# A change to a kernel

A Trainium2 kernel in raw Bass. Each change is traced through the code before it is run; then its result is given, and at the end why.

## The inputs

From the reference program:

~~~python
D_MODEL = 1024
BATCH = 1
SEQ = 1024
DEPTH = 2
DEC_BATCH = 8
DEC_SEQ = 4
PAST_LEN = 2048
PAGE_SIZE = 128
N_EVEN = (DEPTH + 1) // 2
N_ODD = DEPTH // 2
W_CONV = D_MODEL // 2
CONV_WIDTH = 31
N_HEADS = 8
HEAD_DIM = 64
KV_HEADS = 2
GROUP = N_HEADS // KV_HEADS
W_ATTN = N_HEADS * HEAD_DIM
KV_W = 2 * KV_HEADS * HEAD_DIM
CMP_STRIDE = 16
CMP_BLOCK = 2 * CMP_STRIDE
SEL_BLOCK = 64
N_SEL = 16
WINDOW = 512
Q_BLOCK = 128
W_POOL = D_MODEL
POOL_WINDOWS = (2, 4, 8, 16)
N_POOL_GROUPS = 4
POOL_GROUP_W = W_POOL // N_POOL_GROUPS
POOL_MAX = 16
LN_EPS = 1e-5
NEG_INF = -1e30
SEL_FORCE = 1e9
DEEPNORM_ALPHA = (2 * DEPTH) ** 0.25
DEEPNORM_BETA = (8 * DEPTH) ** -0.25
EVEN_SPLITS = (W_CONV, W_CONV, W_CONV, W_ATTN, KV_W, KV_W, KV_W, 3 * N_HEADS, W_ATTN)
E_IN = 3 * W_CONV + 2 * W_ATTN + 3 * KV_W + 3 * N_HEADS
kernel_name = 'hybrid_conv_nsa_pool_decoder_step'
~~~

The reference program's inputs, by name, type and shape:

~~~text
x_prompt: float32 [1, 1024, 1024]
x_sample: float32 [8, 4, 1024]
cache_kv_cmp: float32 [1, 160, 128, 2, 2, 64]
cache_kv_sel: float32 [1, 160, 128, 2, 2, 64]
state_win_kv: float32 [1, 8, 512, 2, 2, 64]
state_conv: float32 [1, 8, 30, 512]
state_pool: float32 [1, 8, 15, 1024]
page_table: int32 [8, 16]
w_in_even: float32 [1, 1024, 3352]
w_cmp: float32 [1, 32, 2, 2, 64]
conv_w: float32 [1, 31, 512]
conv_b: float32 [1, 512]
conv_ln_g: float32 [1, 512]
conv_ln_b: float32 [1, 512]
w_out_even: float32 [1, 1024, 1024]
w_in_odd: float32 [1, 1024, 2048]
w_pool_grp: float32 [1, 4, 256, 256]
pool_scale: float32 [1, 1024]
w_out_odd: float32 [1, 1024, 1024]
ln_g: float32 [2, 1024]
ln_b: float32 [2, 1024]
~~~

## The kernel

This version passes the check below. Parts that the changes do not touch are left out, as marked.

~~~python
from contextlib import ExitStack
import numpy as np
import concourse.bass as bass
from concourse import mybir
F32 = mybir.dt.float32
F32R = mybir.dt.float32r
BF16 = mybir.dt.bfloat16
I32 = mybir.dt.int32
ALU = mybir.AluOpType
ACT = mybir.ActivationFunctionType
AX = mybir.AxisListType.X
P = 128
D = 1024
SEQ = 1024
DB, DS = 8, 4
NSAMP = DB * DS
T = SEQ + NSAMP
CH = T // 3
KT = D // P
NTT = SEQ // P + 1
WC = 512
CW = 31
HD = 64
GROUP = 4
PAST, PAGE = 2048, 128
NPG = PAST // PAGE
CSTR = 16
NCP = SEQ // CSTR - 1
NCS = (PAST + DS) // CSTR - 1
SELB = 64
NBLK = PAST // SELB
NFREE = NBLK - 2
# ... lines 33 to 46 left out
M_KV, M_Q, M_AG, M_G, M_BG = 8, 14, 18, 22, 23
# ... lines 48 to 54 left out
def tok(tt):
    return slice(tt * P, min(tt * P + P, T))
def ntok(tt):
    return min(P, T - tt * P)
def program(nc, x_prompt, x_sample, cache_kv_cmp, cache_kv_sel, state_win_kv, state_conv, state_pool, page_table,
# ... lines 60 to 63 left out
    with ctx:
        ctx.enter_context(nc.allow_non_contiguous_dma("small rows and relayouts"))
        base = (nc.sbuf_base + 31) // 32 * 32
        arena = ctx.enter_context(nc.sbuf_tensor("arena", [P, (206016 + 6368) // 4], F32))
        def at(name, shape, dt, off):
            return nc.alloc_sbuf_tensor_at(name, shape, dt, offset=base + off)
# ... lines 70 to 74 left out
        PS = ctx.enter_context(nc.psum_tensor("PS", [P, 8, 512], F32))
        XH = at("XH", [P, KT, T], F32R, 0)
        XL = at("XL", [P, KT, T], F32R, 33792)
# ... lines 78 to 84 left out
        WRAW = at("WRAW", [P, 2, KT, P], F32, 164832)
        WH = at("WH", [P, 2, KT, P], F32R, 173024)
        WL = at("WL", [P, 2, KT, P], F32R, 181216)
        SIG = at("SIG", [P, T], F32, 189408)
# ... lines 89 to 92 left out
        XIN = [at(f"XIN{i}", [P, D], F32, o) for i, o in enumerate(
# ... lines 94 to 99 left out
        def const(name, shape, dt=F32):
            n = int(np.prod(shape[1:])) * (2 if dt == BF16 else 4)
            t = at(name, shape, dt, cur[0])
            cur[0] += (n + 31) // 32 * 32
            return t
        ident = const("ident", [P, P])
        mask_cmp = const("mask_cmp", [P, 120], BF16)
        meanm = const("meanm", [P, P])
        SM = const("SM", [P, 208])
        ULAST_AT = cur[0]
        ULAST = const("ULAST", [P, 4, 62])
        idxf = const("idxf", [P, 56])
        idx = const("idx", [P, 50], I32)
        GTOK_AT = cur[0]
        GTOK = const("GTOK", [P, NTT, 24])
        KCT = const("KCT", [P, 2, 64])
        STAT = const("STAT", [P, 48])
        EPSC = const("EPSC", [P, 1])
        assert cur[0] <= 206016 + 6368, cur[0]
        VC = at("VC", [64, P], F32, ULAST_AT)
        CWT = SM[:, 0:136].rearrange("p (i k) -> p i k", i=4)
        WCT = SM[:, 136:200].rearrange("p (x j) -> p x j", x=2)
        PSC = SM[:, 200:208]
        (s_const, s_rows, s_pt, s_stc, s_idx, s_small, s_smalle, s_xt, s_xh, s_xl) = sems(
            "s_const", "s_rows", "s_pt", "s_stc", "s_idx", "s_small", "s_smalle", "s_xt", "s_xh", "s_xl")
        s_xin = sems(*[f"s_xin{i}" for i in range(NTT)])
# ... lines 126 to 128 left out
        (s_wh, s_wl, s_mm, s_ev, s_u, s_cv, s_conv) = sems(
            "s_wh", "s_wl", "s_mm", "s_ev", "s_u", "s_cv", "s_conv")
        (s_tmt, s_tma, s_tmv, s_gt, s_gtok, s_ut, s_ue, s_kct, s_vct, s_vc, s_mean, s_yc, s_sq, s_sqr, s_yn, s_ys,
         s_ya, s_ah, s_al) = sems(
            "s_tmt", "s_tma", "s_tmv", "s_gt", "s_gtok", "s_ut", "s_ue", "s_kct", "s_vct", "s_vc", "s_mean", "s_yc", "s_sq",
            "s_sqr", "s_yn", "s_ys", "s_ya", "s_ah", "s_al")
        (s_dve, s_pool, s_out, s_gd) = sems("s_dve", "s_pool", "s_out", "s_gd")
        outs = [0]
        xp_rows = x_prompt[0]
        xs_rows = x_sample.rearrange("b t d -> (b t) d")
        w_in = w_in_even[0].rearrange("(k p) e -> p k e", p=P)
        cmp_quarters = cache_kv_cmp[0].rearrange("n (c h j) x g d -> (n c h) (j x g d)", c=8, h=4)
        sel_quarters = cache_kv_sel[0].rearrange("n (c h j) x g d -> (n c h) (j x g d)", c=8, h=4)
        UROW = at("UROW", [32, 2, 512], F32, 202304)
        G = at("G", [24, T], F32, 97152)
        KVROW = at("KVROW", [P, SEQ // P, 512], F32, 84480)
        KWROW = at("KWROW", [P, 4, P], F32, 189408)
        SROW = at("SROW", [NSAMP, 512], F32, 191456)
        KCTS = at("KCTS", [P, DB, P], F32, 101376)
        VCN = at("VCN", [P, DB, P], F32, 105600)
        SMP = at("SMP", [P, 2, DS, DB], F32, GTOK_AT)
        NSQ = 5
        SQ = at("SQ", [P, NSQ, CH], F32, 136256)
        RSTD = at("RSTD", [P, 3, CH], F32, 136256 + NSQ * CH * 4)
        LN_BANK = ((6, 7, 6), (7, 6, 7))
        TM = at("TM", [P, NTT, 768], F32, 164832)
        def values_copied(eng):
            eng.wait_ge(s_tma, 3)
            eng.wait_ge(s_tmv, 2)
# ... lines 158 to 160 left out
        def x_rows(tt):
            return xp_rows[tok(tt), :] if tt < NTT - 1 else xs_rows
        def mm_cols(m):
# ... lines 164 to 171 left out
            if m < M_G:
                return [(O_AG + (m - M_AG) * P, P)]
            if m == M_G:
# ... lines 175 to 186 left out
        def sp_program(sp):
# ... lines 188 to 190 left out
            for m in range(2, NM + 1):
                sp.wait_ge(s_wl, m - 1)
# ... lines 193 to 215 left out
            sp.wait_ge(s_gtok, 1)
            for t in range(DS):
                sp.dma_start(gate_dram[:, :, t, :], GTOK[t:NSAMP:DS, 8, :].rearrange("p (g c) -> p g c", c=3)).then_inc(s_gd, 16)
# ... lines 219 to 233 left out
        def load_w(sp, m):
            at_col = 0
            for c, n in mm_cols(m):
                sp.dma_start(WRAW[:, m % 2, :, at_col:at_col + n], w_in[:, :, c:c + n]).then_inc(s_raw[m % 2], 16)
                at_col += n
        def low(eng, m):
            n = width(m)
            eng.wait_ge(s_wh, m + 1)
            eng.tensor_tensor(WL[:, m % 2, :, 0:n], WRAW[:, m % 2, :, 0:n], WH[:, m % 2, :, 0:n].bitcast(F32),
                              ALU.subtract).then_inc(s_wl, 1)
        def pool_program(po):
            k = [0]
            def link(ins):
                k[0] += 1
                ins.then_inc(s_pool, 1)
                po.wait_ge(s_pool, k[0])
            link(po.memset(ident[:, :], 0.0))
            po.affine_select(out=ident[:, :], in_=ident[:, :], compare_op=ALU.not_equal, fill=1.0, base=0,
                             pattern=[[-1, P]], channel_multiplier=1).then_inc(s_const, 1)
            for r in range(8):
                po.dma_start(idx[r::8, 0:8], page_table.rearrange("b n -> n b")).then_inc(s_pt, 16)
            link(po.iota(idx[:, 48:49], pattern=[[0, 1]], base=0, channel_multiplier=1))
            po.memset(meanm[:, :], 1.0 / WC).then_inc(s_const, 1)
            link(po.memset(mask_cmp[:, :], 0.0))
            link(po.affine_select(out=mask_cmp[:, :], in_=mask_cmp[:, :], compare_op=ALU.is_ge, fill=NEG,
                                  base=CSTR * 56 - 2 * CSTR + 1, pattern=[[-CSTR, 120]], channel_multiplier=1))
# ... lines 260 to 271 left out
            def glu(i):
# ... lines 273 to 275 left out
                link(po.tensor_tensor(us, us, SIG[:, SEQ:T].rearrange("p (b t) -> p b t", b=DB), ALU.mult))
                po.tensor_copy(ULAST[:, i, 0:CW - 1], U[:, i, SEQ:UW])
                po.tensor_copy(ULAST[:, i, CW - 1:].rearrange("p (b t) -> p b t", b=DB), us).then_inc(s_u, 1)
            for m in range(1, LOW_DVE[0]):
                if m in (3, 5, 7, 9):
                    glu(m // 2 - 1)
                low(po, m)
                if m < 8:
                    gather(m)
            for m in range(LOW_DVE[1], NM + 1):
                po.wait_ge(s_wl, m)
                low(po, m)
            pool_masks(po, link)
            for i in range(4):
                po.wait_ge(s_ys, i + 1)
                po.tensor_tensor(Y[:, i, :], Y[:, i, :], AG[i][:, :], ALU.mult).then_inc(s_ya, 1)
            po.wait_ge(s_ya, 4)
            pool_late(po, link)
        def act_program(act):
            load_w(act, 0)
            act.dma_start(ROWS[0:CW, :], conv_w[0]).then_inc(s_rows, 16)
            for r, v in enumerate((conv_b, conv_ln_g, conv_ln_b)):
# ... lines 298 to 300 left out
            def high(m):
# ... lines 302 to 305 left out
                act.activation(WH[:, m % 2, :, 0:n], WRAW[:, m % 2, :, 0:n], ACT.Copy).then_inc(s_wh, 1)
            for tt in range(NTT):
                for hf in range(2):
                    act.wait_ge(s_xt, 2 * tt + hf + 1)
                    act.activation(XH[:, 4 * hf:4 * hf + 4, tok(tt)],
                                   PS[:, 3 + 2 * (tt % 2) + hf, :].rearrange("p (k t) -> p k t", k=4)[:, :, 0:ntok(tt)],
                                   ACT.Copy).then_inc(s_xh, 1)
# ... lines 313 to 317 left out
            def evac(m):
                b0 = 3 * (m % 2)
                three = PS[:, b0:b0 + 3, 0:CH]
                act.wait_ge(s_mm, m + 1)
                if m < M_KV and m % 2 == 0:
                    i = m // 2
                    act.activation(U[:, i, CW - 1:CW - 1 + 2 * CH].rearrange("p (a c) -> p a c", a=2),
                                   PS[:, b0:b0 + 2, 0:CH], ACT.Copy)
                    act.activation(U[:, i, CW - 1 + 2 * CH:UW], PS[:, b0 + 2, 0:SEQ - 2 * CH], ACT.Copy)
                    act.activation(samples(U[:, i, UW:])[:, :, CW - 1:US],
                                   PS[:, b0 + 2, SEQ - 2 * CH:CH].rearrange("p (b t) -> p b t", b=DB),
                                   ACT.Copy).then_inc(s_ev, 1)
                    return
                if m < M_KV:
                    out, f = SIG[:, :], ACT.Sigmoid
                    if m >= 3:
                        act.wait_ge(s_u, m // 2)
                elif m < M_Q:
                    out, f = KV[:, m - M_KV, :], ACT.Copy
                elif m < M_AG:
                    act.wait_ge(s_kct, 2)
                    act.wait_ge(s_cs, 1)
                    out, f = Q[:, m - M_Q, :], ACT.Copy
                elif m < M_G:
                    i = m - M_AG
                    if i < 2:
                        act.wait_ge(s_conv, i + 1)
                    else:
                        act.wait_ge(s_u, 4)
                        act.wait_ge(s_past, 2)
                        act.wait_ge(s_kcts, 1)
                    out, f = AG[i][:, :], ACT.Silu
                elif m == M_G:
                    act.wait_ge(s_rowst, 32)
                    out, f = G[:, :], ACT.Sigmoid
                    three = PS[0:24, b0:b0 + 3, 0:CH]
                else:
                    out, f = BG[:, m - M_BG, :], ACT.Silu
                act.activation(out.rearrange("p (a c) -> p a c", a=3), three, f).then_inc(s_ev, 1)
            def square(n):
                c, i = n // 4, n % 4
                act.wait_ge(s_yc, c + 1)
                if n >= NSQ:
                    act.wait_ge(s_sqr, n - NSQ + 1)
                act.activation(SQ[:, n % NSQ, :], Y[:, i, c * CH:c * CH + CH], ACT.Square).then_inc(s_sq, 1)
            def deviation(c):
                act.wait_ge(s_sqr, 4 * c + 4)
                act.activation(RSTD[:, c, :], PS[:, LN_BANK[1][c], 0:CH], ACT.Sqrt, bias=EPSC[:, :]).then_inc(s_stdc, 1)
            def rows_out(m):
                for n in (2 * (m - 14), 2 * (m - 14) + 1):
                    act.wait_ge(s_rowt, n + 1)
                    if n < 8:
                        ins = act.activation(KVROW[:, n, :], PS[:, 6 + n % 2, :], ACT.Copy)
                    elif n == 8:
                        ins = act.activation(KWROW[:, :, :], PS[:, 6, :].rearrange("p (t c) -> p t c", t=4), ACT.Copy)
                    else:
                        ins = act.activation(SROW[:, :], PS[0:NSAMP, 7, :], ACT.Copy)
                    ins.then_inc(s_rowc, 1)
            def past(a):
                act.wait_ge(s_past, a + 1)
                act.activation(VCN[0:NCS, 4 * a:4 * a + 4, :], PS[0:NCS, 7 - a, :].rearrange("p (b n) -> p b n", b=4), ACT.Copy)\
                    .then_inc(s_vcn, 1)
            for m in range(NM + 1):
# ... lines 381 to 390 left out
                elif m == 19:
                    act.activation(KCTS[:, :, :], ACC[:, 0, :, :], ACT.Copy).then_inc(s_kcts, 1)
                    past(0)
                    past(1)
                elif m == 20:
                    act.wait_ge(s_ut, 1)
                    act.activation(UROW[0:CW - 1, 0, :], PS[0:CW - 1, 6, :], ACT.Copy).then_inc(s_ue, 1)
                    act.activation(UROW[:, 1, :], PS[0:NSAMP, 7, :], ACT.Copy).then_inc(s_ue, 1)
                elif m == 21:
                    act.wait_ge(s_vct, 1)
                    act.activation(VC[0:NCP, :], PS[0:NCP, 6, 0:P], ACT.Copy).then_inc(s_vc, 1)
                elif m == 23:
                    act.wait_ge(s_gt, 1)
                    act.activation(GTOK[:, 0:8, :], PS[:, 7, 0:192].rearrange("p (t g) -> p t g", g=24), ACT.Copy)
                    act.activation(GTOK[0:NSAMP, 8, :], PS[0:NSAMP, 7, 192:216], ACT.Copy).then_inc(s_gtok, 1)
                    for n in range(NSQ):
                        square(n)
                elif m == 24:
                    for n in range(NSQ, 9):
                        square(n)
                    deviation(0)
                    for n in range(9, 12):
                        square(n)
# ... lines 414 to 420 left out
            for n in (0, 2):
                act.wait_ge(s_tmt, n + 1)
                act.activation(*value_rows(n), ACT.Copy).then_inc(s_tma, 1)
            act.wait_ge(s_tmt, 5)
            act.activation(TM[0:NSAMP, 8, 384:768], PS[0:NSAMP, 7, 0:384], ACT.Copy).then_inc(s_tma, 1)
            act_late(act)
        def dve_program(v):
            k = [0]
            def link(ins):
                k[0] += 1
                ins.then_inc(s_dve, 1)
                v.wait_ge(s_dve, k[0])
            v.sem_inc(s_ev, 2)
# ... lines 434 to 436 left out
            def low_x(tt):
                for hf in range(2):
                    v.wait_ge(s_xh, 2 * tt + hf + 1)
                    v.tensor_tensor(XL[:, 4 * hf:4 * hf + 4, tok(tt)],
                                    PS[:, 3 + 2 * (tt % 2) + hf, :].rearrange("p (k t) -> p k t", k=4)[:, :, 0:ntok(tt)],
                                    XHf[:, 4 * hf:4 * hf + 4, tok(tt)], ALU.subtract).then_inc(s_xl, 1)
# ... lines 443 to 469 left out
            def compress_half(p, x, w):
# ... lines 471 to 477 left out
                rows = PS[:, 6 + x, :].rearrange("p (b n) -> p b n", b=4)[:, :, w:w + NCS]
# ... lines 479 to 496 left out
            def conv_samples():
# ... lines 498 to 513 left out
                v.sem_inc(s_cs, 1)
            TAPS = [(pair, t, i) for pair in range(2) for t in range(1, CW) for i in (2 * pair, 2 * pair + 1)]
            done = [0]
            def taps(n):
                for c in range(done[0], min(done[0] + n, len(TAPS))):
# ... lines 519 to 526 left out
                    if done[0] % (2 * (CW - 1)) == 0:
                        v.wait_ge(s_cv, done[0])
                        v.sem_inc(s_conv, 2)
            def low_next(m):
                if LOW_DVE[0] <= m < LOW_DVE[1]:
                    v.wait_ge(s_wl, m)
# ... lines 533 to 550 left out
            for c in range(3):
                v.wait_ge(s_mean, c + 1)
                cols = slice(c * CH, c * CH + CH)
# ... lines 554 to 556 left out
            for c in range(3):
                cols = slice(c * CH, c * CH + CH)
                v.wait_ge(s_stdc, c + 1)
                link(v.reciprocal(RSTD[:, c, :], RSTD[:, c, :]))
                for i in range(4):
                    v.tensor_tensor(Y[:, i, cols], Y[:, i, cols], RSTD[:, c, :], ALU.mult).then_inc(s_yn, 1)
# ... lines 563 to 566 left out
        def pe_program(pe):
            pe.wait_ge(s_const, 1)
            def turn_small():
                pe.wait_ge(s_rows, 16 * 6)
                for i in range(4):
                    pe.transpose(PS[:, 7, 34 * i:34 * i + 34], ROWS[:, i * P:i * P + P], ident[0:34, 0:34])
                for x in range(2):
                    pe.transpose(PS[:, 7, 136 + 32 * x:168 + 32 * x], WCR[:, x * P:x * P + P], ident[0:32, 0:32])
                pe.transpose(PS[:, 7, 200:208], PSR[:, :], ident[0:8, 0:8]).then_inc(s_small, 1)
            def turn_x(tt):
                n = ntok(tt)
                pe.wait_ge(s_xin[tt], 16)
                for hf in range(2):
                    if tt >= 2:
                        pe.wait_ge(s_xl, 2 * (tt - 2) + hf + 1)
                    for j in range(4):
                        ins = pe.transpose(PS[:, 3 + 2 * (tt % 2) + hf, j * P:j * P + n],
                                           XIN[tt][0:n, (4 * hf + j) * P:(4 * hf + j + 1) * P], ident[0:n, 0:n])
                    ins.then_inc(s_xt, 1)
            def compress(p, x):
# ... lines 587 to 591 left out
                if j == 0:
                    pe.wait_ge(s_xc[load % 2], 64 * (load // 2 + 1))
                for b in range(4):
                    ins = pe.transpose(PS[:, 6 + x, b * P:b * P + P],
                                       XC[:, load % 2, b, 256 * j + P * x:256 * j + P * x + P], ident[:, :])
                ins.then_inc(s_cpt, 1)
            def block(m, kk, cs=range(3), halves=()):
                slot, mcols = m % 2, width(m)
                for n, (w, x) in enumerate(((WH, XH), (WH, XL), (WL, XH))):
                    for step, p, side in halves:
                        if step == 3 * kk + n:
                            compress(p, side)
                    for c in cs:
                        ins = pe.matmul(PS[0:mcols, 3 * slot + c, 0:CH], w[:, slot, kk, 0:mcols], x[:, kk, c * CH:(c + 1) * CH],
                                        start=(kk == 0 and n == 0), stop=(kk == KT - 1 and n == 2))
                return ins
            def first(c, kks):
                pe.wait_ge(s_xl, 6 * c + 6)
                if c == 0:
                    pe.wait_ge(s_wl, 1)
# ... lines 612 to 627 left out
            for a in range(2):
                if a == 0:
                    pe.wait_ge(s_xl, 16)
                for i in range(4):
                    ins = pe.transpose(PS[:, 6 + a, 120 * i:120 * i + 120], STC[:, a, i * P:i * P + P], ident[0:120, 0:120])
                ins.then_inc(s_small, 1)
            first(2, range(KT)).then_inc(s_mm, 1)
            pe.wait_ge(s_const, 2)
# ... lines 636 to 653 left out
            def one(m, between=()):
                pe.wait_ge(s_wl, m + 1)
# ... lines 656 to 664 left out
            def turn_rows(n):
                if n >= 2:
                    pe.wait_ge(s_rowc, n - 1)
                for x in range(4):
# ... lines 669 to 674 left out
                    ins = pe.transpose(out, src, ident[:, :])
                ins.then_inc(s_rowt, 1)
            def turn_past(a):
                for b in range(4):
                    ins = pe.transpose(PS[0:NCS, 7 - a, b * P:b * P + P], ACC[:, 1, 4 * a + b, 0:NCS], ident[:, :])
# ... lines 680 to 696 left out
            for i in range(4):
                pe.transpose(PS[0:CW - 1, 6, i * P:i * P + P], ULAST[:, i, 0:CW - 1], ident[:, :])
                ins = pe.transpose(PS[0:NSAMP, 7, i * P:i * P + P], ULAST[:, i, CW - 1:], ident[:, :])
            ins.then_inc(s_ut, 1)
            one(21)
            pe.wait_ge(s_ue, 2)
            pe.wait_ge(s_kct, 2)
            pe.transpose(PS[0:NCP, 6, 0:P], KCT[:, 1, 0:NCP], ident[:, :]).then_inc(s_vct, 1)
            one(M_G)
            one(23)
            pe.wait_ge(s_ev, 2 + M_G + 1)
            for tt in range(NTT):
                n = ntok(tt)
                ins = pe.transpose(PS[0:n, 7, 24 * tt:24 * tt + 24], G[:, tok(tt)], ident[0:24, 0:24])
            ins.then_inc(s_gt, 1)
            pe.wait_ge(s_vc, 1)
            pe.wait_ge(s_conv, 4)
            mean(0)
            pe.wait_ge(s_gtok, 1)
            one(24, ((2, mean, 1), (5, mean, 2)))
            variance(0)
# ... lines 718 to 720 left out
            for n in range(5):
                if n == 4:
                    pe.wait_ge(s_stdc, 3)
                    for j, x in enumerate((3, 4, 5)):
                        ins = pe.transpose(PS[0:NSAMP, 7, j * P:j * P + P], KV[:, x, SEQ:T], ident[:, :])
                else:
                    if n == 3:
                        pe.wait_ge(s_stdc, 2)
                    for t in range(2):
                        for a in range(2):
                            ins = pe.transpose(PS[:, 3 + n, (2 * t + a) * P:(2 * t + a) * P + P], KV[:, 3 + 2 * a, tok(2 * n + t)],
                                               ident[:, :])
                ins.then_inc(s_tmt, 1)
            pe_late(pe)
        (s_sc, s_nm, s_exp, s_rc, s_scl, s_tpt, s_pted, s_ptea, s_pv, s_om, s_oh, s_ol) = sems(
            "s_sc", "s_nm", "s_exp", "s_rc", "s_scl", "s_tpt", "s_pted", "s_ptea", "s_pv", "s_om", "s_oh", "s_ol")
# ... lines 737 to 739 left out
        PT = [at(f"PT{i}", [P, 512], F32, o) for i, o in enumerate((61952, 64000, 123520))]
# ... lines 741 to 743 left out
        CMPB, SELBR, WINB = 0, 1, 2
        UNITS = [(qt, gp, br) for qt in (3, 2, 1, 0, 4, 5, 6, 7) for gp in range(2) for br in (SELBR, WINB, CMPB)]
# ... lines 746 to 792 left out
        def probs(u, x, k0, n):
            return {SELBR: PRS, WINB: PRW, CMPB: PRC}[UNITS[u][2]][:, x, k0:k0 + n]
# ... lines 795 to 813 left out
        unit_last_turn = {u: t for t, (u, i) in enumerate(TURNS)}
        PV_PARTS = 6
        todo = {e: {} for e in ("PE", "DVE", "ACT", "POOL")}
        def step(engine, kind, what, ns, *after):
            todo[engine].setdefault(kind, []).append((what, ns, [x for x in after if x]))
        for p in range(NP):
            u, n = p // 2, nkeys(p // 2)
            step("PE", "S", ("S", p), 120 + 1.8 * n, *{("E", w // 2, w % 2) for w in row_waits[2 * p:2 * p + 2] if w >= 0})
            for h in range(2):
                step("DVE", "M", ("M", p, h), 110 + 1.06 * n, ("S", p))
                step("ACT", "E", ("E", p, h), 250 + 0.84 * n, ("M", p, h), ("T", unit_last_turn[u - 3]) if u >= 3 else None)
            step("DVE", "R", ("R", p), 170 if UNITS[u][2] != CMPB else 450, ("E", p, 1))
            step("POOL", "C", ("C", p), 660 + 1.7 * n, ("R", p))
        for t, (u, i) in enumerate(TURNS):
            step("PE", "T", ("T", t), 520, ("C", 2 * u), ("C", 2 * u + 1), ("P", t - 2) if t >= 2 else None)
            step("PE", "V", ("V", t), 550, ("P", t), ("O", u // 3 - 1) if u % 3 == 0 and i == 0 and u else None)
        for n in range(NO):
            step("DVE", "O", ("O", n), 420, ("V", unit_last_turn[3 * n + 2]))
        step("DVE", "Q", ("queries",), 1800)
        for i in range(4):
            step("POOL", "A", ("cast", i), 1030)
            step("DVE", "H", ("H", i), 1250, ("cast", i))
        RANK_LAG = 1000
        BANK7 = []
        bank7 = [None]
        def fill(x, ns, *after):
            step("PE", "X", x, ns, bank7[0], *after)
            if x[0] != "pv" or x[2] == PV_PARTS - 1:
                BANK7.append(x)
        def take(engine, x, ns, *after):
            step(engine, "X", ("take", x), ns, x, *after)
            bank7[0] = ("take", x)
        fill(("csc",), 1200, ("queries",))
        step("DVE", "X", ("cmax",), 800, ("csc",))
        step("ACT", "X", ("cexp",), 750, ("cmax",))
        bank7[0] = ("cexp",)
        step("DVE", "X", ("cnorm",), 800, ("cexp",))
        fill(("gs",), 800, ("cnorm",))
        take("DVE", ("gs",), 1400)
        fill(("pct",), 400, ("take", ("gs",)))
        take("ACT", ("pct",), 450)
        step("POOL", "X", ("gather", 0, 0), 5000)
        step("POOL", "X", ("prep",), 3300)
        step("POOL", "X", ("gather", 0, 1), 5000, ("H", 3))
        step("DVE", "X", ("prep2",), 1000, ("prep",))
# ... lines 859 to 905 left out
        for kk in range(4):
            step("ACT", "W", ("woh", kk), 1060, ("S", NP - 1), ("late", ("pv", 1, 4 if kk > 1 else 0), 6000))
            step("DVE" if kk % 2 else "POOL", "W", ("wol", kk), 1100 if kk % 2 else 2700, ("woh", kk))
        for tt in range(2):
# ... lines 910 to 944 left out
        def scores_of(p, h):
            u, b0 = p // 2, row_bank[2 * p + h]
# ... lines 947 to 957 left out
        def pe_attention(pe):
            def values(t, u, i):
# ... lines 960 to 965 left out
                for h in range(2):
                    hb = HD * h
                    v, rows = {SELBR: (TM[:, kt, 384 + hb:384 + hb + HD], P), WINB: (TM[:, kt, 640 + hb:640 + hb + HD], P),
# ... lines 969 to 975 left out
            def sample(x):
# ... lines 977 to 1007 left out
                elif x[0] in ("sc", "scw"):
                    bank7_free(x)
                    b0 = 4 * x[1] + (2 * x[2] if x[0] == "scw" else 0)
# ... lines 1011 to 1065 left out
                elif x[0] == "ot":
                    bank7_free(x)
                    pe.transpose(PS[:, 7, 0:P], OS[:, x[1], :], ident[:, :]).then_inc(s_xf, 1)
            pe.wait_ge(s_ev, 2 + NM + 1)
            values_from = next(p for p in range(NP) if max(row_bank[2 * p:2 * p + 2]) + banks_each(p // 2) > 3)
            for ev in order["PE"]:
                if ev == ("S", values_from):
                    values_copied(pe)
                if ev[0] == "S":
# ... lines 1075 to 1079 left out
                    for b in range(0, nk, 512):
                        w = min(512, nk - b)
                        for h in range(2):
# ... lines 1083 to 1086 left out
                            ins = pe.matmul(PS[:, row_bank[j] + b // 512, 0:w], Q[hb:hb + HD, g, tok(qt)],
# ... lines 1088 to 1090 left out
                elif ev[0] == "T":
                    t = ev[1]
                    u, i = TURNS[t]
                    pe.wait_ge(s_scl, 4 * u + 4)
                    cols = NCP if UNITS[u][2] == CMPB else P
                    if t >= 2:
                        pe.wait_ge(*evac_count(t - 2))
                    for h in range(2):
                        for gl in range(2):
                            c = 256 * h + P * gl
                            ins = pe.transpose(PS[0:cols, 4 + t % 2, c:c + P], probs(u, 2 * gl + h, i * P, cols), ident[:, :])
                    ins.then_inc(s_tpt, 1)
                elif ev[0] == "V":
                    values(ev[1], *TURNS[ev[1]])
                elif ev[0] == "Y":
                    pe.wait_ge(s_exp, 2 * NP)
                    pe_out_part(pe, 0, ev[1], range(FIRST_KK))
                else:
                    sample(ev)
        def evacuate_turn(eng, copy, t, sem):
            u = TURNS[t][0]
            eng.wait_ge(s_tpt, t + 1)
            if t >= 3:
                eng.wait_ge(s_pv, t - 2)
            rows = NCP if UNITS[u][2] == CMPB else P
            copy(PT[t % 3][0:rows, :], PS[0:rows, 4 + t % 2, :]).then_inc(sem, 1)
        def act_attention(act):
            copy = lambda o, i: act.activation(o, i, ACT.Copy)
            def exponential(p, h):
                u, c = p // 2, stat(p, h)
                if u >= 3 and h == 0:
                    act.wait_ge(s_tpt, unit_last_turn[u - 3] + 1)
                act.wait_ge(s_nm, 2 * p + h + 1)
                act.activation(probs(u, 2 * (p % 2) + h, 0, nkeys(u)), scores_of(p, h), ACT.Exp, bias=NMX[:, c:c + 1],
                               scale=-1.0, accum_out=DEN[:, c:c + 1]).then_inc(s_exp, 1)
            def sample(x):
# ... lines 1127 to 1131 left out
                elif x[0] == "sexp":
                    _, a, k = x
                    act.wait_ge(s_snm, a + 1)
                    half = (PAST + NSAMP) // 2
                    t, i, total = ((SS[:, 0:half], 2, EDN[:, 2:3]), (SS[:, half:], 2, EDN2[:, :]), (SW[:, :], 3, EDN[:, 3:4]))[k]
                    act.activation(t, t, ACT.Exp, bias=ENM[:, i:i + 1], scale=-1.0, accum_out=total).then_inc(s_eex, 1)
                elif x[0] == "take" and x[1][0] in ("pct", "kt", "pt"):
                    x = x[1]
                    act.wait_ge(s_xf, bank7_filled(x))
                    if x[0] == "pct":
                        ins = copy(PTC[:, :, :], PS[:, 7, 0:2 * P].rearrange("p (a r) -> p a r", a=2))
                    elif x[0] == "kt":
                        act.wait_ge(s_rank, 2)
                        ins = copy(KTS[x[1] % 4][:, :], PS[:, 7, :])
                    elif x[2] < 4:
                        ins = copy(turned(4 * x[2], 4), PS[:, 7, :].rearrange("p (j r) -> p j r", j=4))
# ... lines 1148 to 1164 left out
        def dve_attention(v, link):
# ... lines 1166 to 1175 left out
            def sample(x):
# ... lines 1177 to 1228 left out
                elif x[0] == "take":
# ... lines 1230 to 1246 left out
                    elif x[0] == "new":
                        lowest(SS[:, PAST:], PS[:, 7, 0:NSAMP], NEWM[:, a, :], LOW[:, 4:5])
                        lowest(SW[:, WIN:], PS[:, 7, NSAMP:2 * NSAMP], NEWM[:, a, :], LOW[:, 6:7]).then_inc(s_xe, 1)
# ... lines 1250 to 1257 left out
            for ev in order["DVE"]:
# ... lines 1259 to 1272 left out
                elif ev[0] == "H":
                    i = ev[1]
                    v.wait_ge(s_ah, i + 1)
                    v.tensor_tensor(XL[:, i, :], Y[:, i, :], XHf[:, i, :], ALU.subtract).then_inc(s_al, 1)
# ... lines 1277 to 1287 left out
            v.sem_inc(s_done_attn, 1)
        (s_masks,) = sems("s_masks")
        def pool_masks(po, link):
            po.wait_ge(s_urow, 16 * (1 + DB))
            link(po.memset(MASKC[:, :], 0.0))
            link(po.affine_select(out=MASKC[:, SEQ - P:SEQ], in_=MASKC[:, SEQ - P:SEQ], compare_op=ALU.is_ge, fill=NEG, base=0,
                                  pattern=[[-1, P]], channel_multiplier=1))
            link(po.memset(MASKW[:, :], 0.0))
            link(po.affine_select(out=MASKW[:, 0:P], in_=MASKW[:, 0:P], compare_op=ALU.is_ge, fill=NEG, base=-1,
                                  pattern=[[1, P]], channel_multiplier=-1))
            link(po.affine_select(out=MASKW[:, WIN:WIN + P], in_=MASKW[:, WIN:WIN + P], compare_op=ALU.is_ge, fill=NEG, base=0,
                                  pattern=[[-1, P]], channel_multiplier=1))
            po.sem_inc(s_masks, 1)
            po.wait_ge(s_vrow, 48)
            link(po.memset(GSM[:, :], 0.0))
            for g in range(GROUP):
                link(po.affine_select(out=GSM[:, :].rearrange("p (a g t) -> p a g t", g=GROUP, t=DS),
                                      in_=GSM[:, :].rearrange("p (a g t) -> p a g t", g=GROUP, t=DS),
                                      compare_op=ALU.not_equal, fill=1.0, base=-DS * g,
                                      pattern=[[-16, 8], [0, GROUP], [-1, DS]], channel_multiplier=1))
            po.sem_inc(s_masks, 1)
        def pool_attention(po, link):
# ... lines 1310 to 1316 left out
            for ev in order["POOL"]:
# ... lines 1318 to 1349 left out
                elif ev[0] == "cast":
# ... lines 1351 to 1353 left out
                    po.tensor_copy(XH[:, i, :], Y[:, i, :]).then_inc(s_ah, 1)
# ... lines 1355 to 1387 left out
        def pool_prep(po, link):
# ... lines 1389 to 1393 left out
            link(po.affine_select(out=new, in_=new, compare_op=ALU.is_ge, fill=NEG, base=0,
                                  pattern=[[P, 2], [-32, DB], [0, DS]], channel_multiplier=1))
            po.affine_select(out=new, in_=new, compare_op=ALU.is_ge, fill=NEG, base=31,
                             pattern=[[-P, 2], [32, DB], [0, DS]], channel_multiplier=-1).then_inc(s_prep, 1)
            link(po.memset(LT[:, :, :], 1.0))
            po.affine_select(out=LT[:, :, :], in_=LT[:, :, :], compare_op=ALU.is_ge, fill=0.0, base=-1,
                             pattern=[[1, NFREE], [-1, NFREE]], channel_multiplier=0).then_inc(s_prep, 1)
        def act_join(act):
            act.wait_ge(s_done_attn, 1)
            for tt in range(NTT):
                act.activation(XH[:, 4:8, tok(tt)], BG[:, :, tok(tt)], ACT.Copy).then_inc(s_oh, 1)
            act.wait_ge(s_ol, NTT)
            act_out_weights(act, 0, range(4, KT))
        def dve_join(v):
            def low(tt):
                v.wait_ge(s_oh, tt + 1)
                v.tensor_tensor(XL[:, 4:8, tok(tt)], BG[:, :, tok(tt)], XHf[:, 4:8, tok(tt)], ALU.subtract).then_inc(s_ol, 1)
# ... lines 1411 to 1417 left out
        TILES = (0, 1, 2, 3, 4, 5, 8, 6, 7)
# ... lines 1419 to 1431 left out
        def wait_out(eng, layer, name, value):
            eng.wait_ge(OUT[name], value + (LEFT[name] if layer else 0))
        def wait_wol(eng, layer, kk):
            if layer:
                wait_out(eng, 1, "wol", kk + 1)
            else:
                eng.wait_ge(OUT[("wol", "wod")[kk % 2]], kk // 2 + 1)
# ... lines 1439 to 1443 left out
        def sp_out_loads(sp, layer):
            s = OUT
            def rows():
# ... lines 1447 to 1502 left out
        def act_out_weights(act, layer, kks=range(KT)):
            s = OUT
            for kk in kks:
# ... lines 1506 to 1509 left out
                act.activation(WOH[:, kk, :], raw_out(layer, kk), ACT.Copy).then_inc(s["woh"], 1)
        def dve_out_weight(v, kk):
            wait_out(v, 0, "woh", kk + 1)
            v.tensor_tensor(WOL[:, kk, :], raw_out(0, kk), WOH[:, kk, :].bitcast(F32), ALU.subtract).then_inc(OUT["wod"], 1)
# ... lines 1514 to 1516 left out
        def pool_out_samples(po, layer):
            po.wait_ge(*((s_ml, KT) if layer else (s_ol, NTT)))
            po.memset(XS[:, :, 0:NSAMP].bitcast(F32), 0.0).then_inc(OUT["xs"], 1)
            for i, x in enumerate((XH, XL)):
                po.tensor_copy(XS[:, :, NSAMP * (i + 1):NSAMP * (i + 2)], x[:, :, SEQ:T]).then_inc(OUT["xs"], 1)
        def pool_out_weight(po, layer, kk):
# ... lines 1523 to 1525 left out
            po.tensor_tensor(WOL[:, kk, :], raw_out(layer, kk), WOH[:, kk, :].bitcast(F32), ALU.subtract).then_inc(OUT["wol"], 1)
# ... lines 1527 to 1535 left out
        def pe_out_part(pe, layer, tt, kks):
            tile, b0 = TILES[tt], out_bank(layer, tt)
# ... lines 1538 to 1550 left out
        def pe_out_samples(pe, layer, tt):
            b0 = out_bank(layer, tt)
# ... lines 1553 to 1560 left out
        def pe_out_last(pe, layer, tt):
            tile, b0 = TILES[tt], out_bank(layer, tt)
# ... lines 1563 to 1613 left out
        def dve_out(v, link, layer):
            s = OUT
            def low(tt):
                tile = TILES[tt]
                n = ntok(tile)
                for hf in range(2):
                    wait_out(v, layer, "xh", 2 * tt + hf + 1)
                    v.tensor_tensor(XL[:, 4 * hf:4 * hf + 4, tok(tile)],
                                    PS[:, 4 + 2 * (tt % 2) + hf, :].rearrange("p (k t) -> p k t", k=4)[:, :, 0:n],
                                    XHf[:, 4 * hf:4 * hf + 4, tok(tile)], ALU.subtract).then_inc(s["xl"], 1)
            for tt in range(NTT):
                n, b0 = ntok(TILES[tt]), out_bank(layer, tt)
# ... lines 1626 to 1634 left out
                if tt == NTT - 1:
                    for hf in range(2):
                        half = slice(512 * hf, 512 * hf + 512)
# ... lines 1638 to 1665 left out
            if layer == 0:
                v.memset(V[:, :, 0:PMAX - 1], 0.0).then_inc(s_hist, 1)
                v.sem_inc(s_ev2, 2)
                for tt in range(NTT - 3, NTT):
                    low(tt)
        def act_out(act, layer):
            s = OUT
            def high(tt):
                tile = TILES[tt]
                n = ntok(tile)
                for hf in range(2):
                    wait_out(act, layer, "xt", 2 * tt + hf + 1)
                    act.activation(XH[:, 4 * hf:4 * hf + 4, tok(tile)],
                                   PS[:, 4 + 2 * (tt % 2) + hf, :].rearrange("p (k t) -> p k t", k=4)[:, :, 0:n],
                                   ACT.Copy).then_inc(s["xh"], 1)
# ... lines 1681 to 1710 left out
        def load_w2(sp, m):
            sp.dma_start(WRAW[:, m % 2, :, :], w_in2[:, :, m * P:m * P + P]).then_inc(s_raw2[m % 2], 16)
# ... lines 1713 to 1737 left out
        def pe_mixer(pe):
# ... lines 1739 to 1747 left out
            def one(slot):
                b0 = 3 * slot
# ... lines 1750 to 1755 left out
            def two(pair):
                for slot in range(2):
                    pe.wait_ge(s_wl2, pair * 2 + (slot + 1))
                    pe.wait_ge(s_ev2, pair * 2 + (slot + 1))
# ... lines 1760 to 1795 left out
        def act_mixer(act):
            def high(m):
# ... lines 1798 to 1800 left out
                act.activation(WH[:, m % 2, :, :], WRAW[:, m % 2, :, :], ACT.Copy).then_inc(s_wh2, 1)
# ... lines 1802 to 1804 left out
            for m in range(NM2):
                b0 = 3 * (m % 2)
                act.wait_ge(s_mm2, m + 1)
                if m < KT:
# ... lines 1809 to 1818 left out
                    act.activation(samples(V[:, m, VW:])[:, :, PMAX - 1:VS],
                                   PS[:, last, SEQ - 2 * CH:CH].rearrange("p (b t) -> p b t", b=DB),
                                   ACT.Copy).then_inc(s_ev2, 1)
# ... lines 1822 to 1826 left out
                if m == VLAST_AFTER + 2:
                    act.wait_ge(s_vst, 16 * (1 + DB))
                    act.wait_ge(s_graw, 16)
                    act.activation(GH[:, :, :], GRAW[:, :, :], ACT.Copy).then_inc(s_gh, 1)
                    act.wait_ge(s_pooled, 1)
                    for ct in range(2):
                        act.activation(D0H[:, ct, 0:SEQ], V[:, ct, PMAX - 1:VW], ACT.Copy)
                        act.activation(D0H[:, ct, SEQ:T].rearrange("p (b t) -> p b t", b=DB),
                                       samples(V[:, ct, VW:])[:, :, PMAX - 1:VS], ACT.Copy).then_inc(s_d0h, 1)
            for ct in range(2, KT):
                act.wait_ge(s_d, ct + 1)
                act.activation(XH[:, ct, 0:SEQ], V[:, ct, PMAX - 1:VW], ACT.Copy)
                act.activation(XH[:, ct, SEQ:T].rearrange("p (b t) -> p b t", b=DB),
                               samples(V[:, ct, VW:])[:, :, PMAX - 1:VS], ACT.Copy).then_inc(s_dh, 1)
            for ct in range(KT):
                act.wait_ge(s_gm, 2 * (ct // 2) + 2)
                act.wait_ge(s_ge, ct + 1)
                act.activation(XH[:, ct, :], GT[:, ct, :], ACT.Copy).then_inc(s_mh, 1)
# ... lines 1845 to 1847 left out
        def pool_mixer_weights(po):
            for m in range(2):
                po.wait_ge(s_wh2, m + 1)
                po.tensor_tensor(WL[:, m, :, :], WRAW[:, m, :, :], WH[:, m, :, :].bitcast(F32), ALU.subtract).then_inc(s_wl2, 1)
            for m in range(2, NM2):
                po.wait_ge(s_wh2, m + 1)
                po.tensor_tensor(WL[:, m % 2, :, :], WRAW[:, m % 2, :, :], WH[:, m % 2, :, :].bitcast(F32),
                                 ALU.subtract).then_inc(s_wl2, 1)
            po.wait_ge(s_gh, 1)
            po.tensor_tensor(GL[:, :, :], GRAW[:, :, :], GH[:, :, :].bitcast(F32), ALU.subtract).then_inc(s_gl, 1)
        def dve_mixer(v, link):
            for i in range(3):
                wait_out(v, 0, f"st{i}", 16 * (NTT // 3))
            v.sem_inc(s_ve2, 1)
# ... lines 1862 to 1870 left out
            v.sem_inc(s_sti, 1)
# ... lines 1872 to 1891 left out
            v.sem_inc(s_pooled, 1)
# ... lines 1893 to 1895 left out
            v.tensor_copy(VROW[:, 1, :], flat(PS[0:NSAMP, 6:8, :])).then_inc(s_ve, 1)
            for ct in range(2):
                v.wait_ge(s_d0h, ct + 1)
                v.tensor_tensor(D0L[:, ct, 0:SEQ], V[:, ct, PMAX - 1:VW], D0H[:, ct, 0:SEQ].bitcast(F32), ALU.subtract)
                v.tensor_tensor(D0L[:, ct, SEQ:T].rearrange("p (b t) -> p b t", b=DB),
                                samples(V[:, ct, VW:])[:, :, PMAX - 1:VS],
                                D0H[:, ct, SEQ:T].bitcast(F32).rearrange("p (b t) -> p b t", b=DB), ALU.subtract).then_inc(s_d0l, 1)
            v.wait_ge(s_mm2, NM2)
            v.sem_inc(s_d, KT)
            def low_pooled(ct):
                v.wait_ge(s_dh, ct - 1)
                v.tensor_tensor(XL[:, ct, 0:SEQ], V[:, ct, PMAX - 1:VW], XHf[:, ct, 0:SEQ], ALU.subtract)
                v.tensor_tensor(XL[:, ct, SEQ:T].rearrange("p (b t) -> p b t", b=DB),
                                samples(V[:, ct, VW:])[:, :, PMAX - 1:VS],
                                XHf[:, ct, SEQ:T].rearrange("p (b t) -> p b t", b=DB), ALU.subtract).then_inc(s_dl, 1)
# ... lines 1911 to 1915 left out
            def low_gated(ct):
                v.wait_ge(s_mh, ct + 1)
                v.tensor_tensor(XL[:, ct, :], GT[:, ct, :], XHf[:, ct, :], ALU.subtract).then_inc(s_ml, 1)
# ... lines 1919 to 2006 left out
~~~

## The check

Each version is built for the chip and then run in the instruction-level simulator with its race detector on. The run must end, and the outputs must be finite and agree with the reference within bounds. A version can fail by a data race, a semaphore race, a deadlock, NaN or inf, wrong values, a read of memory that it has not written, or a refusal by the build. The simulator fills memory that was never written with NaN and refuses most reads of bytes that still belong to an earlier tile.

## Change 1, to the kernel above

~~~diff
--- before.py
+++ after.py
@@ -825,7 +825,7 @@
             step("DVE", "R", ("R", p), 170 if UNITS[u][2] != CMPB else 450, ("E", p, 1))
             step("POOL", "C", ("C", p), 660 + 1.7 * n, ("R", p))
         for t, (u, i) in enumerate(TURNS):
-            step("PE", "T", ("T", t), 520, ("C", 2 * u), ("C", 2 * u + 1), ("P", t - 2) if t >= 2 else None)
+            step("PE", "T", ("T", t), 350, ("C", 2 * u), ("C", 2 * u + 1), ("P", t - 2) if t >= 2 else None)
             step("PE", "V", ("V", t), 550, ("P", t), ("O", u // 3 - 1) if u % 3 == 0 and i == 0 and u else None)
         for n in range(NO):
             step("DVE", "O", ("O", n), 420, ("V", unit_last_turn[3 * n + 2]))
@@ -1097,8 +1097,11 @@
                         pe.wait_ge(*evac_count(t - 2))
                     for h in range(2):
                         for gl in range(2):
-                            c = 256 * h + P * gl
-                            ins = pe.transpose(PS[0:cols, 4 + t % 2, c:c + P], probs(u, 2 * gl + h, i * P, cols), ident[:, :])
+                            for a in range(2):
+                                rows = slice(64 * a, 64 * a + 64)
+                                c = 256 * (t % 2) + 64 * (2 * h + gl)
+                                ins = pe.transpose(PS[0:cols, 4 + a, c:c + 64], probs(u, 2 * gl + h, i * P, cols)[rows, :],
+                                                   ident[rows, rows])
                     ins.then_inc(s_tpt, 1)
                 elif ev[0] == "V":
                     values(ev[1], *TURNS[ev[1]])
@@ -1113,7 +1116,9 @@
             if t >= 3:
                 eng.wait_ge(s_pv, t - 2)
             rows = NCP if UNITS[u][2] == CMPB else P
-            copy(PT[t % 3][0:rows, :], PS[0:rows, 4 + t % 2, :]).then_inc(sem, 1)
+            half = slice(256 * (t % 2), 256 * (t % 2) + 256)
+            copy(PT[t % 3][0:rows, :].rearrange("p (x a q) -> p x a q", a=2, q=64),
+                 PS[0:rows, 4:6, half].rearrange("p a (x q) -> p x a q", q=64)).then_inc(sem, 1)
         def act_attention(act):
             copy = lambda o, i: act.activation(o, i, ACT.Copy)
             def exponential(p, h):
~~~

### Trace

1. Hunks.
- Hunk 1: the cost estimate of step ("T", t) drops from 520 to 350. It feeds `order[...]`; the dependency list is the same.
- Hunk 2: each "T" event issues 8 transposes of 64 rows instead of 4 of 128. The output is `PS[0:cols, 4 + a, c:c + 64]` with `c = 256 * (t % 2) + 64 * (2 * h + gl)`. Inputs are `probs(...)[rows, :]` and `ident[rows, rows]`. One `s_tpt` increment per turn remains.
- Hunk 3: `evacuate_turn` reads `PS[0:rows, 4:6, half]`, both banks, and writes `PT[t % 3]` through a 4-D view. Waits on `s_tpt`, `s_pv` and the increment of `sem` are unchanged.

2. Shapes and operands of the new transposes.
- Input `probs(u, x, i * P, cols)[rows, :]` is [64, cols]. Output is [cols, 64]. Identity is [64, 64].
- a = 0: both operands start at partition 0. a = 1: both start at partition 64, and `ident[64:128, 64:128]` is an identity block, written by `po.affine_select` before `pe.wait_ge(s_const, 1)`.
- The Trainium skill, "TensorE: Matmul & The Clock Gate", states that the tile row comes from the operands' start partition, at 0/32/64/96. Start 64 is on that list, and the output starts at partition 0.
- Do two row tiles write one bank? a = 0 writes only bank 4, a = 1 only bank 5, so within the turns each bank has one row tile.
- Largest column: t odd, h = 1, gl = 1 gives c = 256 + 192 = 448, ending at 512, the end of the bank. In bounds.

3. Layout of the evacuation.
- Source: `PS[0:rows, 4:6, half]` is [rows, 2, 256], rearranged to [rows, x=4, a=2, q=64]. Element (x, a, q) is bank 4 + a, column 256(t % 2) + 64x + q.
- Destination: element (x, a, q) is `PT` column 128x + 64a + q.
- Hunk 2 puts query row 64a + q of head slot x = 2h + gl at exactly that source position. The old `PT` column was 256h + 128gl + query row = 128(2h + gl) + 64a + q. The two match.
- For CMPB, cols = rows = NCP = 1024 // 16 - 1 = 63, so the copy reads partitions 0 to 62, all written by the turn. No unwritten bytes are read and `values` gets the same `PT` contents.

4. Byte ranges and waits, turn by turn.

| t | PE waits | old target | new target | evacuation reads |
|---|---|---|---|---|
| 0 | `s_scl` | bank 4 | banks 4, 5, cols 0:256 | banks 4, 5, cols 0:256 |
| 1 | `s_scl` | bank 5 | banks 4, 5, cols 256:512 | banks 4, 5, cols 256:512 |
| 2 | `s_scl`, `evac_count(0)` | bank 4 | banks 4, 5, cols 0:256 | same |
| 3 | `s_scl`, `evac_count(1)` | bank 5 | banks 4, 5, cols 256:512 | same |
| last | `s_scl`, `evac_count(t - 2)` | bank 4 + t % 2 | banks 4, 5, half t % 2 | same |

- By bytes, turn t overwrites the half of turn t - 2, and `pe.wait_ge(*evac_count(t - 2))` orders that. The read after write is ordered by `eng.wait_ge(s_tpt, t + 1)`, with the increment on the last transpose of the turn. The byte-level reuse is closed by those two lines.

5. Bank-level check: does anything order turn t + 1 on PE against the evacuation of turn t?
- Evacuation 0 starts once `s_tpt` >= 1 and reads banks 4 and 5, columns 0:256, from partition 0.
- Turn 1 has `if t >= 2:` false, so it waits only on `pe.wait_ge(s_scl, 4 * u + 4)`. That semaphore counts scaled probabilities. When turn 1 belongs to the same unit u as turn 0, the wait was already met for turn 0.
- Turn 1 writes banks 4 and 5, columns 256:512, from partition 0. These are the same banks and the same quadrants as evacuation 0.
- In the other direction, evacuation t waits for `s_tpt` >= t + 1 and `s_pv` >= t - 2. Neither value implies that turn t + 1 has finished.
- For a middle trip, turn t + 1 waits `evac_count(t - 1)`, one short of evacuation t.
- One indirect order is possible: `step("PE", "V", ("V", t), 550, ("P", t), ...)` makes V(t) follow evacuation t, so if `order["PE"]` placed every V(t) before T(t + 1) the wait would cover it. The step for T(t + 1) lists ("P", t - 1), not ("P", t) or ("V", t). While evacuation t runs, V(t) is not ready in the model and T(t + 1) is, whenever its unit is scaled. The three `PT` slots and `s_pv >= t - 2` allow that run-ahead. The ordering loop itself (lines 910 to 944) is left out.
- The Trainium skill, "PSUM — Partial Sum Buffer", states that a TensorE write and a ScalarE or VectorE read on one bank × quadrant collide even on disjoint columns, and that PSUM must be guarded by bank, not by address. The old code met this by `4 + t % 2`; the new code does not. Finding: an unordered PE write and evacuation read in banks 4 and 5.

6. Two evacuations against each other. The semaphores `s_pted` and `s_ptea`, and the `eng` argument, indicate that evacuations are shared between VectorE and ScalarE. Evacuations t and t + 1 wait only on `s_tpt` and `s_pv`. On different engines both now read banks 4 and 5, and the same PSUM page counts read against read as a collision. Which engine takes which turn is left out, so this is a possible second instance of the same fault.

7. First use of the banks. Turn 0 now touches bank 5 one turn earlier. `value_rows` reads banks 3 + n, and `values_copied(pe)` waits `s_tma` >= 3 and `s_tmv` >= 2 at ("S", values_from). Whether that precedes T(0) depends on `row_bank` and the order, both left out. A fault here would again be an unordered PSUM access.

8. Hunk 1 and deadlock. A smaller estimate can shift events in `order`. The dependency lists and the printed waits keep their values, and `s_tpt` still rises by 1 per turn, to len(TURNS). T events stay in one list `todo["PE"]["T"]`. The printed lines form no new cycle.

9. Weighing. Values, shapes, bounds and counts agree (steps 2 to 4, 8). A build refusal of the 64-row tile or the 4-D PSUM view would come earlier, but no printed rule is broken. The bank conflict of step 5 follows from printed waits and arises at the first pair T(t + 1), evacuation t with no V(t) between them on PE, probably t = 0. The forecast is a PSUM bank conflict reported as a data race.

Verdict before the run: it fails with a data race (chance of passing: 17 in 100).

### Result

The version failed with a data race.

~~~text
PsumBankConflict: PSUM bank conflict (core 0): Activation READ(PS) and the earlier PE WRITE(PS) both use PSUM bank 4, partitions 0-31, and nothing orders them: the earlier instruction is PE instruction #2429 and engine Activation is only synchronized with PE instructions through #2422.
Prior Instruction I-7758 :  PE Matmult out=[dt.float32@PS_set+2496:[[4096, 128], [1, 64]]] in=[dt.float32@ident_81_set:[[128, 64], [1, 64]], dt.float32@PRS_104_set+3200:[[4096, 64], [1, 128]]] start_tensor_calc=True stop_tensor_calc=True is_transpose=True tile_size=(64, 128) tile_position=(0, 0) 
Current Instruction I-1544 : ACT Activation wait:S[s_tpt]>=1 out=[dt.float32@PT0_107_set:[[512, 128], [1, 512]]] in=[dt.float32@PS_set+2048:[[4096, 128], [64, 4], [512, 2], [1, 64]], 0, 1, 0] func=ActivationFunctionType.Copy  update:S[s_ptea]++1
~~~

## Trying a fix

Step 5 found it: Activation's evacuation 0 (`s_tpt` >= 1) is ordered only through #2422, turn 0's end; #2429 is turn 1's write at bank 4, column 448. With both banks shared, turn t must wait for evacuation t - 1, in `step` and on PE; this also orders step 6's evacuations.

~~~diff
--- before.py
+++ after.py
@@ -826,5 +826,5 @@
             step("POOL", "C", ("C", p), 660 + 1.7 * n, ("R", p))
         for t, (u, i) in enumerate(TURNS):
-            step("PE", "T", ("T", t), 350, ("C", 2 * u), ("C", 2 * u + 1), ("P", t - 2) if t >= 2 else None)
+            step("PE", "T", ("T", t), 350, ("C", 2 * u), ("C", 2 * u + 1), ("P", t - 1) if t >= 1 else None)
             step("PE", "V", ("V", t), 550, ("P", t), ("O", u // 3 - 1) if u % 3 == 0 and i == 0 and u else None)
         for n in range(NO):
@@ -1094,6 +1094,6 @@
                     pe.wait_ge(s_scl, 4 * u + 4)
                     cols = NCP if UNITS[u][2] == CMPB else P
-                    if t >= 2:
-                        pe.wait_ge(*evac_count(t - 2))
+                    if t >= 1:
+                        pe.wait_ge(*evac_count(t - 1))
                     for h in range(2):
                         for gl in range(2):
~~~

Turn t now follows evacuation t - 1, and evacuation t follows turn t, so all accesses to banks 4 and 5 within the turns form one chain across both copying engines. The matching step dependency should keep V(t - 4), which evacuation t - 1 needs, ahead of T(t) on PE, so no deadlock is expected. The risk is that the shifted `order` exposes a missing order in left-out sample work; it weighs less than the closed fault. Chance of passing: 77 in 100.

The patched version passed the check.

The patched version keeps the 64-row split, and its outputs agree with the reference within the bounds; it was not run on a chip. The patch cures the fault. It gives up the overlap of turn t + 1 with evacuation t, so the alternating column halves no longer buy run-ahead. The forecast's account of V(t - 4) on PE rests on the left-out "P" steps and ordering loop. That `evac_count(t - 1)` gives the semaphore and count of evacuation t - 1 also rests on a left-out definition. Hunk 1 was not tested alone.

## Why change 1 failed

The rule, from the message and from the Trainium skill, "PSUM — Partial Sum Buffer": two engines on one bank × quadrant must be ordered, even on disjoint columns. Before the change, `4 + t % 2` put adjacent turns in different banks, and `evac_count(t - 2)` guarded the reuse of each bank.

On a chip, an overlap in time raises `PSUM_COLLISION` and colliding reads mostly return wrong data, by that page (not run).

The trace in hindsight. Step 5 decided it, and step 9 named the pair, turn 1 against evacuation 0; both hold.

The first result settles three doubts: the build accepts the 64-row tiles and the 4-D PSUM view; no V event stands between turns 0 and 1 on PE; ScalarE evacuates turn 0 (`s_ptea`). The patched version's pass bears out the value match of step 3.

Steps 5 and 8 rested on the left-out ordering loop, step 6 on the unseen split of turns between engines, step 7 on `row_bank` and `value_rows`. Step 6's read-against-read conflict was not seen in a run. The patched version excludes it: evacuation t + 1 waits for turn t + 1 through `s_tpt`, and that turn waits for evacuation t. No fault of the kind in step 7, and no deadlock, showed in the patched version, whose step dependencies differ from those of step 8.

To carry over. When a change moves PSUM double-buffering from alternating banks to alternating column halves of shared banks, check each wait by bank × quadrant: a wait on the evacuation of turn t - 2 protects the bytes but leaves the writes of turn t + 1 unordered against the evacuation of turn t.
